# A change to a kernel

A Trainium2 kernel in raw Bass. Each change is traced through the code before it is run; then its result is given, and at the end why.

## The inputs

From the reference program:

~~~python
D_MODEL = 1024
BATCH = 1
SEQ = 1024
DEPTH = 1
DEC_BATCH = 8
DEC_SEQ = 1
PAST_LEN = 1024
PAGE_SIZE = 128
HEAD_DIM = 64
H_A = 8
KV_A = 2
G_A = H_A // KV_A
H_B = 8
WINDOW_A = 128
DILATIONS = ((128, 1), (512, 4), (2048, 16))
WINDOW_B = 2048
BLOCK = 128
BAND = 128
ROT_DIM = HEAD_DIM // 4
ROPE_THETA = 500000.0
Q_A = H_A * HEAD_DIM
K_A = KV_A * HEAD_DIM
Q_B = H_B * HEAD_DIM
D_MIX = Q_A + Q_B
D_IN = Q_A + 2 * K_A + 3 * Q_B
SPLITS = (Q_A, Q_A + K_A, Q_A + 2 * K_A, Q_A + 2 * K_A + Q_B, Q_A + 2 * K_A + 2 * Q_B)
PEER_HEADS = 8
PEER_QDIM = 256
N_KEYS = 128
N_EXPERTS = N_KEYS * N_KEYS
PEER_TOPK = 16
PEER_CHUNK = 128
EPS = 1e-6
kernel_name = 'hymba_swa_sink_dilated_peer_step'
_drawn_inputs = setup_inputs
def setup_inputs(seed: int = 0) -> dict:
    key = jax.random.key(seed)
    ks = jax.random.split(key, 17)
    nrm = lambda k, shape, scale: scale * jax.random.normal(k, shape, jnp.float32)
    w_a_buf = min(WINDOW_A, PAST_LEN)
    w_b_buf = min(WINDOW_B, PAST_LEN)
    return {
        'x_prompt': nrm(ks[0], (BATCH, SEQ, D_MODEL), 1.0),
        'x_sample': nrm(ks[1], (DEC_BATCH, DEC_SEQ, D_MODEL), 1.0),
        'cache_swa_kv': nrm(ks[2], (DEPTH, DEC_BATCH, w_a_buf, 2, KV_A, HEAD_DIM), 1.0),
        'cache_dil_kv': nrm(ks[3], (DEPTH, DEC_BATCH, w_b_buf, 2, H_B, HEAD_DIM), 1.0),
        'attn_norm': 1.0 + nrm(ks[4], (DEPTH, D_MODEL), 0.02),
        'w_in': nrm(ks[5], (DEPTH, D_MODEL, D_IN), D_MODEL ** -0.5),
        'sinks': nrm(ks[6], (DEPTH, H_A), 0.5),
        'out_norm_a': 1.0 + nrm(ks[7], (DEPTH, Q_A), 0.02),
        'out_norm_b': 1.0 + nrm(ks[8], (DEPTH, Q_B), 0.02),
        'w_out': nrm(ks[9], (DEPTH, D_MIX, D_MODEL), D_MIX ** -0.5),
        'ffn_norm': 1.0 + nrm(ks[10], (DEPTH, D_MODEL), 0.02),
        'peer_w_q': nrm(ks[11], (DEPTH, D_MODEL, PEER_HEADS * PEER_QDIM), D_MODEL ** -0.5),
        'peer_sub_keys': nrm(ks[12], (DEPTH, PEER_HEADS, 2, N_KEYS, PEER_QDIM // 2), (PEER_QDIM // 2) ** -0.5),
        'peer_u': nrm(ks[13], (DEPTH, N_EXPERTS, D_MODEL), D_MODEL ** -0.5),
        'peer_v': nrm(ks[14], (DEPTH, N_EXPERTS, D_MODEL), PEER_HEADS ** -0.5),
        'final_norm': 1.0 + nrm(ks[15], (D_MODEL,), 0.02),
    }
def setup_inputs(seed=0):
    import zlib
    import numpy as np
    out = dict(_drawn_inputs(seed))
    spreads = {}
    factors = {'sinks': 6.324,
     'out_norm_a': 10.429,
     'out_norm_b': 10.375,
     'ffn_norm': 10.481,
     'final_norm': 8.112}
    for name, (base, spread) in spreads.items():
        noise = np.random.default_rng([zlib.crc32(name.encode()), seed]).standard_normal(out[name].shape)
        drawn = base * np.exp(spread * noise) if base else spread * noise
        out[name] = jnp.asarray(drawn.astype(out[name].dtype))
    for name, factor in factors.items():
        out[name] = (out[name] * factor).astype(out[name].dtype)
    return out
~~~

## The kernel

This version passes the check below. Parts that the changes do not touch are left out, as marked.

~~~python
import math
from contextlib import ExitStack
import concourse.bass as bass
from concourse import mybir
F32 = mybir.dt.float32
U32 = mybir.dt.uint32
I32 = mybir.dt.int32
ALU = mybir.AluOpType
ACT = mybir.ActivationFunctionType
AX_X = mybir.AxisListType.X
P = 128
D = 1024
NT = 8
NS = 8
# ... lines 15 to 18 left out
KEYS = 128
# ... lines 20 to 29 left out
GROUPS = ((0,), (1, 2), (3, 4), (5, 6), (7, SAMPLE))
ORDER = tuple(t for g in GROUPS for t in g)
OI = {t: i for i, t in enumerate(ORDER)}
RING = 7
ROWS = 3
NEAR = 3
WIDE = 264
# ... lines 37 to 42 left out
EARLY = 1
HELD = [("kva", 0)] + [x for x in PARTS if x[0] not in ("kva", "kb")]
# ... lines 45 to 60 left out
def width_of(group):
    return sum(rows_of(t) for t in group)
def prompt_of(group):
    return tuple(t for t in group if t != SAMPLE)
def projection_stages(g):
    out, later = [], []
    def ripe(now):
        for item in [x for x in later if x[0] <= now]:
            out.append(item[1])
# ... lines 70 to 73 left out
    for c, half in PARTS:
        if c == CHUNKS[0] and half:
            out += [("xm", g, 0), ("xr", g, 0)]
        for t in GROUPS[g]:
            out.append(("z", (c, half), t))
            now += 1
            ripe(now)
            if half:
                later.append((now + 1, ("ze", c, t)))
# ... lines 83 to 121 left out
        after = first[i + 1] if i + 1 < len(first) else [None, None]
# ... lines 123 to 125 left out
def ranking_stages(g):
# ... lines 127 to 146 left out
    for h in range(HEADS):
        one, other = ranks(h), scores(h + 1) if h + 1 < HEADS else []
        while one or other:
            if len(one) >= len(other):
                out.append(one.pop(0))
            else:
                out.append(other.pop(0))
# ... lines 154 to 165 left out
PHASES.append((ranking_stages(LAST) + [(kind, 0, 0) for kind in ("sr0", "sr1", "sr2", "sr3", "sge", "sgd")],))
# ... lines 167 to 185 left out
def times_of(s):
# ... lines 187 to 191 left out
    if kind == "z":
        return (("PE", 1.9 if a[0] == "kva" else 3.6),)
    if kind == "ze":
        return (("ACT", 0.7),) + ((("DVE", 1.7),) if a != "vb" else ())
    if kind == "o":
        return (("PE", 7.2),)
    if kind == "r0":
        return (("DVE", 3.4),)
    return {
        "xq": (("ACT", 1.4),), "xg": (("DVE", 2.7),), "xm": (("PE", 2.6 * len(GROUPS[a] if kind == "xm" else ())),),
        "xr": (("DVE", 3.4),), "zt": (("PE", 0.5 if a == "kva" else 1.8),),
        "zv": (("ACT", 0.35 if a == "kva" else 0.65),),
        "s": (("PE", 0.8 if first else 0.6 + 0.25 * n),), "sm": (("DVE", 1.9 if first else 1.3 + 0.14 * n),),
        "se": (("ACT", 1.4 if first else 1.3 + 0.12 * n),), "p": (("PE", 0.9 if first else 0.8 + 0.4 * n),),
        "pe": (("ACT", 0.5 if first else 0.9 + 0.12 * n),), "v": (("PE", 0.7 if first else 0.7 + 0.3 * n),),
        "vd": (("DVE", 0.6),), "vo": (("ACT", 0.6),),
        "n1": (("ACT", 1.5),), "n2": (("DVE", 2.9),), "n3": (("ACT", 1.3),), "nt": (("PE", 3.3),), "ng": (("ACT", 2.4),),
        "ox": (("DVE", 1.35),), "os": (("ACT", 1.3),), "on": (("DVE", 2.9),), "oh": (("DVE", 1.4),),
        "ht": (("PE", 3.3),), "hv": (("ACT", 1.3),),
        "q": (("PE", 3.0 if len(group) == 1 else 4.0),), "qe": (("ACT", 0.4),), "k": (("PE", 0.45 * max(len(group), 2)),),
        "qt": (("PE", 0.7),), "qc": (("ACT", 0.4),),
        "ke": (("ACT", 0.4),), "r1": (("DVE", 2.4),), "r2": (("DVE", 2.0),), "r3": (("DVE", 2.1),),
        "ge": (("ACT", 0.3),), "gd": (("DVE", 0.9),),
        "sin": (("DVE", 2.2),), "smul": (("DVE", 2.7 if b == 0 else 1.6),), "ssc": (("PE", 1.6),),
        "ssm": (("DVE", 2.6),), "sse": (("ACT", 1.2),), "ssd": (("DVE", 1.5),), "spr": (("PE", 1.5),),
        "spe": (("ACT", 1.0),), "spv": (("PE", 2.4),), "sod": (("DVE", 2.0),), "sfo": (("PE", 1.8),),
# ... lines 218 to 220 left out
def merged(queues):
    queues = [list(q) for q in queues]
    spread = (1.0, SPREAD)
    def work(q):
        return sum(time for s in q for _, time in times_of(s))
    total = [work(q) for q in queues]
    out = []
    while any(queues):
        i = max((i for i, q in enumerate(queues) if q), key=lambda i: -(1.0 - work(queues[i]) / total[i]) * spread[i])
        out.append(queues[i].pop(0))
# ... lines 231 to 234 left out
def filled(first, second):
# ... lines 236 to 238 left out
        at = places_in(line)
        inputs.update({n: inputs_of(n, line, at) for n in range(len(line))})
    ends, free, next_ = ({}, {}), {}, [0, 0]
    def begin(i):
        n = next_[i]
        ready = max([ends[i][m] + HOP for m in known[i][n]], default=0.0)
        return max(ready, free.get(times_of(lines[i][n])[0][0], 0.0))
    while next_[0] < len(first) or next_[1] < len(second):
# ... lines 247 to 255 left out
        for on, time in times_of(lines[i][n]):
            now = free[on] = max(now, free.get(on, 0.0)) + time
        ends[i][n] = now
        next_[i] += 1
        out.append(lines[i][n])
# ... lines 261 to 263 left out
def inputs_of(n, stages, places):
# ... lines 265 to 268 left out
    def last(*kinds):
        return [m for m in range(n) if stages[m][0] in kinds][-1:]
    def items(k, back):
        before = [m for m in range(n) if stages[m][0] == k]
# ... lines 273 to 275 left out
    if kind == "z":
        return at("xg", b, 0) + last("ze") + ([] if early else last("sm") + last("ox"))
    if kind == "ze":
        return at("z", (a, 1), b) + last("zt") + at("xr", GROUP_OF[b], 0)
    if kind == "zt":
        if early:
            return at("ze", a, b) + last("zv")
        return at("ze", a, b) + items("zv", 2) + last("pe") + last("hv") + last("ng")
    if kind == "zv":
        return at("zt", a, b)
    if kind == "s":
        return (last("zv") + last("ze") if b == 0 else []) + items("sm", two) + items("vo", two) + last("ox")
    if kind == "sm":
        return at("s", a, b) + items("p", two) + (last("z") + last("nt") + last("ht") if b == 0 else [])
    if kind == "se":
        return at("sm", a, b)
    if kind == "p":
        return at("se", a, b) + items("pe", two) + (items("vo", 2) if a == 0 else []) + (last("zv") + last("hv") + last("ng") if b == 0 else [])
    if kind == "pe":
        return at("p", a, b) + items("v", two) + (last("z") if b == 0 else [])
# ... lines 296 to 301 left out
    if kind == "q":
        return last("hv") + last("ke") + last("vo")
    if kind == "qe":
        return at("q", a, b) + last("k")
    if kind == "qt":
        return at("qe", a, b)
    if kind == "qc":
        return at("qt", a, b) + last("k")
# ... lines 310 to 315 left out
    if kind == "ge":
        return last("r1")
    if kind == "gd":
        return at("ge", a, b)
    return {
        "xq": last("nt") + (last("v") if a % 2 else []), "xg": at("xq", a, 0),
        "xm": last("xq") + (last("vo") if a != EARLY else []), "xr": last("xm"),
        "n1": last("vo") + last("so") + last("p"), "n2": last("n1"), "n3": last("n2"), "nt": last("n3") + last("pe"),
        "ng": last("nt"), "o": last("ng") + last("ox") + last("sm"), "ox": last("o"), "os": last("ox") + last("nt"),
        "on": last("os"), "oh": last("on"), "ht": last("oh") + last("ng") + last("hv"), "hv": last("ht"),
        "sin": last("v") + last("oh") + last("n3"), "ssc": last("smul") + last("sm"), "ssm": last("ssc"), "sse": last("ssm"),
        "ssd": last("sse"), "spr": last("ssd") + last("ng"), "spe": last("spr"), "spv": last("spe"), "sod": last("spv"),
        "sfo": last("sod"), "so": last("sfo"), "sr0": last("ke"), "sge": last("sr1"), "sgd": last("sge"),
    }.get(kind, [])
def weights_of(n):
# ... lines 331 to 340 left out
    for chunk in chunks:
        if chunk in W_AT and W_AT[chunk][1]:
            b, i = W_AT[chunk]
            out.append(AT[user_of(W_LOADS[b][i - 1])])
    return out
def user_of(chunk):
    kind, g, part = chunk
    if kind == "in":
        return "z", part, GROUPS[max(g, EARLY)][-1]
    if kind == "out":
        return "o", GROUPS[g][-1], part[0]
    return "k", g, 2 * part + 1
BASE = [s for phase in PHASES for s in (filled(*phase) if phase[-1] == projection_stages(EARLY) else merged(phase))]
AT = places_in(BASE)
ENGINES = ("PE", "ACT", "DVE")
LINES = {"PE": ("weigh",), "ACT": ("gate", "diag", "seed", "final"), "DVE": ("weigh", "final", "dot")}
URGENT = {"gate": 0.4, "seed": 0.55, "diag": 0.5, "weigh": 0.6, "final": 0.7, "dot": 1.0}
PACE = 2.75
PE_BIAS = -1.0
# ... lines 360 to 365 stand in the diff
S_SETS = 4
class Planner:
    def __init__(self):
        self.on_pe = {}
        self.order = {e: [] for e in ENGINES}
        self.free = dict.fromkeys(ENGINES, 0.0)
        self.parts = {e: [(n, i, time) for n, s in enumerate(BASE) for i, (on, time) in enumerate(times_of(s)) if on == e]
                      for e in ENGINES}
        self.inputs = [inputs_of(n, BASE, AT) for n in range(len(BASE))]
        self.weights = [weights_of(n) for n in range(len(BASE))]
        self.frees = [m for x in self.weights for m in x]
        self.base = dict.fromkeys(ENGINES, 0)
        self.part_end, self.begins = {}, {}
        self.given = {}
        for n, s in enumerate(BASE):
            if s[0] == "r3":
                self.given.update({(t, s[2]): n for t in s[6]})
            if s[0] == "gd":
                self.given.update({("g", t, s[2]): n for t in GROUPS[s[1]]})
            if s[0] == "sgd":
                self.given[SAMPLE, 0] = n
        self.picks = {(e, k): self.pick_line(e, k) for e in ENGINES for k in LINES[e]}
        self.pick = dict.fromkeys(self.picks, 0)
        self.ends = {}
# ... lines 390 to 395 stand in the diff
        if s[0] == "ze" and s[1] in ("kb", "vb"):
            return 1.4 if s[1] == "vb" else 0.7
        if s[0] == "ht":
            return 1.4
        if s[0] in ("n1", "oh") and s[1] == 0:
            return 11.0
        if s[0] in ("smul", "spv"):
            return 0.9
        return 0.0
    def deadlines(self):
        self.by = []
        cost = [sum(time for on, time in times_of(s) if on != "ACT") for s in BASE]
        marks = [(self.given[0, 0], 0)]
        for t in ORDER[1:]:
            p = [p for p in range(PLACES) if pick_u(p) is not None and tile_of(pick_u(p)) == t][0]
            for h in range(HEADS if t != SAMPLE else 1):
                n = self.given[t, h]
                if n > marks[-1][0]:
                    marks.append((n, max(p + TOPK * h - 10, 1)))
        total = [sum(cost[:n + 1]) for n, _ in marks]
        i = 0
        self.by = [0.0] * (marks[0][0] + 1)
        while i + 1 < len(marks):
            j = max(range(i + 1, len(marks)), key=lambda j: (total[j] - total[i]) / (marks[j][1] - marks[i][1]))
            done = 0.0
            for n in range(marks[i][0] + 1, marks[j][0] + 1):
                done += cost[n]
                self.by.append(marks[i][1] + (marks[j][1] - marks[i][1]) * done / (total[j] - total[i]))
            i = j
        self.by += [PLACES] * (len(BASE) - len(self.by))
        for n, p in marks[1:]:
            reach = {n: 0.0}
            for m in range(n, -1, -1):
                if m in reach:
                    own = sum(time + HOP for _, time in times_of(BASE[m]))
# ... lines 431 to 434 left out
    def pick_line(self, e, k):
        places = [p for p in range(PLACES) if pick_u(p) is not None]
        finals = [final_at(p) for p in places if final_at(p) is not None]
        if k == "dot":
            return [("dot", p, 1.31) for p in places]
        if k == "weigh":
            return [("weigh", p, 1.85 if e == "PE" else 1.36) for p in places]
# ... lines 442 to 449 left out
    def ready_stage(self, e):
        if self.base[e] == len(self.parts[e]):
            return None
        n, i, _ = self.parts[e][self.base[e]]
# ... lines 454 to 473 left out
        if BASE[n][0] == "r3":
            for t in BASE[n][6]:
                if OI[t] >= SLOTS and ("fsum", ORDER[OI[t] - SLOTS]) not in self.ends:
# ... lines 477 to 481 left out
        if BASE[n][0] == "ox":
# ... lines 483 to 485 left out
            elif t >= ROWS:
                if ("frows", t - ROWS) not in self.ends:
                    return None
                ready = max(ready, self.ends["frows", t - ROWS] + 2 * FETCH)
        return ready
    def ready_pick(self, e, line):
        while self.pick[e, line] < len(self.picks[e, line]):
            kind, p, _ = self.picks[e, line][self.pick[e, line]]
            if kind == "dot":
                return self.landed.get(p)
            if kind == "gate":
                if ("dot", p) not in self.ends:
# ... lines 498 to 501 left out
                if self.on_pe[p] and u[0] == "f":
                    return max(self.ends["seed", p], self.ends["dot", p]) if ("seed", p) in self.ends else None
                return None if at is None else max(at, self.ends["dot", p])
            if kind == "seed":
                if p not in self.on_pe:
                    return None
                if not self.on_pe[p]:
                    self.pick[e, line] += 1
                    continue
# ... lines 511 to 514 left out
                if older and len([q for q in self.on_pe if self.on_pe[q] and q < p]) >= DIAGS:
                    if ("weigh", older[0]) not in self.ends:
                        return None
                    at = None if at is None else max(at, self.ends["weigh", older[0]])
                return at
            if kind == "fsum":
                mine = [q for q in range(PLACES) if pick_u(q) is not None and tile_of(pick_u(q)) == p]
                if any(("weigh", q) not in self.ends for q in mine):
                    return None
                return max(self.ends["weigh", q] for q in mine)
            if kind == "fsq":
                return self.ends.get(("fsum", p))
            if kind == "fscale":
                return self.ends.get(("fsq", p))
            if kind == "frows":
                return self.ends.get(("fscale", p))
            gate = self.ends.get(("gate", p))
            if gate is None:
                return None
            if self.on_pe[p] != (e == "PE" or kind == "diag"):
                self.pick[e, line] += 1
                continue
            if kind == "diag":
                return gate
            if e == "PE":
                t = tile_of(pick_u(p))
                if OI[t] and ("fsum", ORDER[OI[t] - 1]) not in self.ends:
                    return None
                free = self.ends["fsum", ORDER[OI[t] - 1]] if OI[t] else 0.0
                return max(free, self.ends["diag", p]) if ("diag", p) in self.ends else None
            return gate
        return None
    def share(self, p, at):
# ... lines 548 to 550 left out
        waits = {"PE": 0.5, "DVE": 0.0}
        for q in range(max(p - RING, 0), p):
            if q in self.on_pe and ("weigh", q) not in self.ends:
                waits["PE" if self.on_pe[q] else "DVE"] += 1.85 if self.on_pe[q] else 1.36
        for q in range(p, min(p + RING, PLACES)):
            if pick_u(q) is not None and ("dot", q) not in self.ends and self.landed.get(q, at + 1.0) <= at:
                waits["DVE"] += 1.31
        for e in waits:
            waits[e] += max(self.free[e], at)
# ... lines 560 to 562 left out
        self.on_pe[p] = waits["PE"] + PE_BIAS <= waits["DVE"]
    def send(self):
# ... lines 565 to 574 left out
        ready = max(ready, self.part_end[key] + (HOP if u[0] == "f" else 12.0))
        if self.sent < RING:
            if self.sent < len(HELD):
                last = AT["z", HELD[self.sent], GROUPS[EARLY][-1]]
                if (last, 0) not in self.part_end:
                    return False
                ready = max(ready, self.part_end[last, 0] + HOP)
        else:
            done = self.ends.get(("weigh", self.gathers[self.sent - RING]))
            if done is None:
                return False
            ready = max(ready, done + HOP)
        self.pool = ready + POOL
        if p % 40 == 20 and p < 80:
            self.others.append((ready, 11.0))
        for job in sorted(j for j in self.others if j[0] <= ready):
            self.dma = max(self.dma, job[0]) + job[1]
            self.others.remove(job)
        self.dma = max(self.dma, ready + 1.3) + (DMA8 if u[0] == "f" else DMA8 + 1.33)
# ... lines 594 to 599 stand in the diff
                pass
            best = None
            for e in ENGINES:
                stage = self.ready_stage(e)
                now = self.free[e]
                first = None
                if stage is not None:
                    n = self.parts[e][self.base[e]][0]
                    first = (max(now, stage), 0 if self.by[n] <= self.place() else 2, "stage")
                for line in LINES[e]:
                    pick = self.ready_pick(e, line)
                    if pick is not None:
                        other = (max(now, pick), URGENT[line], line)
                        first = other if first is None else min(first, other)
                if first is not None and (best is None or first[:2] < best[0][:2]):
                    best = (first, e)
# ... lines 616 to 621 stand in the diff
                self.begins.setdefault(n, at)
                self.part_end[n, i] = self.free[e] = at + time
                if i + 1 == len(times_of(BASE[n])):
                    us = self.transfers_of(n) + 2.6 * self.frees.count(n)
                    if us:
                        self.others.append((at + time + 0.5, us))
                self.order[e].append(("stage", n))
            else:
                kind, p, time = self.picks[e, what][self.pick[e, what]]
                if kind == "dot":
                    self.share(p, at + time + GATE_PE)
                if kind == "gate" and self.on_pe[p] and pick_u(p)[0] == "f":
                    time = GATE_PE
                self.pick[e, what] += 1
# ... lines 636 to 641 stand in the diff
        n = self.pick["DVE", "dot"]
        return self.picks["DVE", "dot"][n][1] if n < len(self.picks["DVE", "dot"]) else PLACES
    def engine_order(self, e):
        out, n = [], 0
        for kind, x in self.order[e]:
            if kind == "stage":
                out += [("stage", BASE[m]) for m in range(n, x + 1)]
                n = x + 1
            else:
                out.append((kind, x))
        return out + [("stage", s) for s in BASE[n:]]
    def in_time(self):
        at = [(self.part_end[n, len(times_of(s)) - 1], 0, n, ("stage", s)) for n, s in enumerate(BASE)]
        latest = 0.0
        for p in range(PLACES):
            latest = max(latest, self.ends.get(("dot", p), latest))
            at.append((latest, 1, p, ("place", p)))
        for t in ORDER:
            at.append((self.ends["frows", t], 2, t, ("final", t)))
            at.append((self.ends["frows", t] + RELOAD, 3, t, ("reload", t)))
# ... lines 662 to 666 left out
Z_ITEMS = [(s[1][0], s[2]) for s in BASE if s[0] == "z" and s[1][1]]
# ... lines 668 to 674 left out
PICKS = [p for p in range(PLACES) if pick_u(p) is not None]
ENTRY = {p: i for i, p in enumerate(PICKS)}
PE_PLACES = [p for p in PICKS if ON_PE[p]]
PE_ORD = {p: i for i, p in enumerate(PE_PLACES)}
# ... lines 679 to 681 left out
def pe_through(t):
    upto = [p for p in PE_PLACES if OI[tile_of(pick_u(p))] <= OI[t]]
    return len(upto), sum(tile_of(pick_u(p)) == t for p in upto)
def build(nc, x_all, xT_all, cache_swa, cache_dil, w_in, sinks, w_out, w_q, keys, peer_uv, ident, gain_cols,
          ffn_gain, final_gain, rope_cs, mask_b, mask_a, mask_sb, mask_sa, iota16, eye8, eye_tok, head_mask, h_rows,
          y_p, y_s, swa_p, dil_p, swa_s, dil_s):
    with ExitStack() as ctx:
        def sb(name, shape, dt=F32):
            return ctx.enter_context(nc.sbuf_tensor(name, shape, dt))
# ... lines 691 to 697 left out
        def scratch(name, shape):
            return nc.dram_tensor(name, shape, F32, kind="Internal").ap()
# ... lines 700 to 713 left out
        S = sb("S", [P, D + 256])
# ... lines 715 to 718 left out
        maskB = sb("maskB", [P, D])
        maskA = sb("maskA", [P, 256])
        hgain = sb("hgain", [P, D])
# ... lines 722 to 724 left out
        qTs = sb("qTs", [P, WIDE])
        qrow = sb("qrow", [P, 2 * KEYS])
# ... lines 727 to 730 left out
        idn = sb("idn", [P, P])
# ... lines 732 to 756 left out
        topif = sb("topif", [P, 2, 2, TOPK])
        cand = sb("cand", [P, 136])
        candv = sb("candv", [P, 2, TOPK])
        candp = sb("candp", [P, 2, TOPK], U32)
        candh = sb("candh", [P, 2, 2, TOPK], U32)
        candf = sb("candf", [P, 2, 2, TOPK])
        onehot = sb("onehot", [P, 2, TOPK, TOPK])
        sel = sb("sel", [P, 2, 2, TOPK])
        gsub = sb("gsub", [P, 3, TOPK])
        gexp = sb("gexp", [P, 3, TOPK])
        gsum = sb("gsum", [P, 3])
        dots = sb("dots", [P, RING])
        cube = sb("cube", [P, RING])
        half = sb("half", [P, RING])
        bent = sb("bent", [P, RING])
        wv = sb("wv", [P, RING])
        sidx = sb("sidx", [64, TOPK], U32)
        sgate = sb("sgate", [64, TOPK])
        idxT = sb("idxT", [P, NS], U32)
# ... lines 776 to 781 stand in the diff
        rest = wbuf[:, 2:4, :].rearrange("p b n -> p (b n)")
        PTf = PT[:, :, :].rearrange("p b n -> p (b n)")
        qTf = qT[:, :, :, :].rearrange("p s b n -> p (s b n)")
        zbuf = [o_all[:, 512 * i:512 * i + 512] for i in range(2)]
        early_zbuf = [hb[:, 1, 512 * i:512 * i + 512] for i in range(2)]
        xT_flat = {t: T[:, GROUP_OF[t] % 2, GROUPS[GROUP_OF[t]].index(t) * D:(GROUPS[GROUP_OF[t]].index(t) + 1) * D]
                   for t in range(NT)}
        xT_flat[SAMPLE] = xT8[:, :]
        xT = {t: x.rearrange("p (k n) -> p k n", k=KD) for t, x in xT_flat.items()}
        hT = [T[:, g % 2, 0:KD * width_of(group)].rearrange("p (k n) -> p k n", k=KD)
              for g, group in enumerate(GROUPS)]
        def squares_of(t):
            R = rows_of(t)
            if GROUP_OF[t] == EARLY:
                buf = hb[:, 2, :] if t == GROUPS[EARLY][0] else accs[:, 2, :]
                return buf.rearrange("p (k n) -> p k n", k=KD)
            buf = PTf if GROUPS[GROUP_OF[t]].index(t) % 2 and t != SAMPLE else S
            return buf[:, (D if t == SAMPLE else 0):(D if t == SAMPLE else 0) + KD * R].rearrange("p (k n) -> p k n", k=KD)
        def x2_of(t):
# ... lines 801 to 805 left out
        def sums_of(g, j):
            return (pA if g == EARLY else pM)[:, 2 * j:2 * j + 2]
# ... lines 808 to 847 left out
        acc = pb("acc", [P, D])
# ... lines 849 to 851 left out
        pA = pb("pA", [P, 512])
        c_in = sem("c_in")
        c2_in = sem("c2_in")
# ... lines 855 to 901 left out
        q_ev = sem("q_ev")
# ... lines 903 to 905 left out
        k_ev = sem("k_ev")
# ... lines 907 to 943 left out
        Z_UPTO = [sum(len(CHUNKS) * len(GROUPS[i]) for i in range(g + 1)) for g in range(len(GROUPS))]
        ZT_UPTO = [sum(4 * sum(t != SAMPLE for t in GROUPS[i]) for i in range(g + 1))
                   for g in range(len(GROUPS))]
        def stores_of(slot, x):
            return sum(ZBUF[y] % 2 == slot and (y[1] == SAMPLE or y[0] == "kb" or y == ("kva", NT - 1))
# ... lines 949 to 951 left out
        def _(sp):
            def chunk_of(part):
                c, half = part
                w = COLS[c][1]
                c0 = KD * sum(COLS[x][1] for x in CHUNKS[:CHUNKS.index(c)]) + 4 * w * half
# ... lines 957 to 981 left out
            for b in range(4):
                for i in range(len(W_LOADS[b]) - 1):
# ... lines 984 to 987 left out
                    next_load.setdefault(at, []).append((b, i + 1))
# ... lines 989 to 1027 left out
            def wait_zbuf(g):
                last = Z_ITEMS[Z_UPTO[g] - 1]
                for slot in range(2):
                    need(sp, zb_out[slot], 16 * stores_of(slot, last))
# ... lines 1032 to 1104 left out
            for dst, src in ((idn[:, :], ident), (gcol[:, :, :], gain_cols)):
# ... lines 1106 to 1115 left out
            for dst, src in ((maskB[:, :], mask_b), (maskA[:, :], mask_a), (sink[:, :], sinks.broadcast_to([P, HEADS])),
                             (hgain[:, :], ffn_gain.broadcast_to([P, D])), (iota[:, :], iota16),
                             (e8[:, :, :], eye8), (tok8[:, :], eye_tok), (hrow[:, :], h_rows), (fgain[:, :], final_gain.broadcast_to([P, D]))):
                sp.dma_start(dst, src).then_inc(c2_in, 16)
            for r in range(NS):
                sp.dma_start(s_sink[r * 8:r * 8 + 8, :], sinks.rearrange("a h -> h a")).then_inc(c2_in, 16)
# ... lines 1122 to 1124 left out
            for what, s in PLAN_SP:
                if what == "stage":
# ... lines 1127 to 1167 left out
                elif what == "final":
                    store_y(s)
                elif what == "reload":
# ... lines 1171 to 1184 left out
        def _(pool):
            def ring_slot_free(entry):
# ... lines 1187 to 1189 left out
                last = PICKS[entry - RING]
                if ON_PE[last]:
                    pool.wait_ge(v_pe, PE_ORD[last] + 1)
                else:
                    pool.wait_ge(v_dve, DVE_ORD[last] + 1)
# ... lines 1195 to 1210 left out
            for p in PICKS:
                u = pick_u(p)
                if u == ("s", 0):
                    pool.wait_ge(sx_in, 32 * HEADS)
                    pool.wait_ge(h_out, 16)
                    pool.wait_ge(c2_in, 16 * (9 + NS))
# ... lines 1217 to 1222 left out
        def _(pe):
            seen = {"ze": 0, "zv": 0, "ox": 0, "hv": 0, "ng": 0, "ke": 0, "sm": 0, "pe": 0, "vo": 0}
            def z(part, t):
# ... lines 1226 to 1245 left out
                for k in range(4):
                    m = pe.matmul((acc if g == EARLY else pS)[0:R, 512 * (i % 2):512 * (i % 2) + w],
                                  xT[t][:, 4 * half + k, :], weights[:, k * w:(k + 1) * w], start=(half == 0 and k == 0),
                                  stop=(half == 1 and k == 3), skip_group_check=True)
# ... lines 1250 to 1260 left out
            def z_transposes(c, t):
# ... lines 1262 to 1273 left out
                for b in range(1 if c == "kva" else 4):
                    m = pe.transpose(out[:, b * P:(b + 1) * P], src[:, b * P:(b + 1) * P], idn[:, :])
# ... lines 1276 to 1304 left out
            def prob_transposes(t, a):
# ... lines 1306 to 1311 left out
                if t == 0:
                    need(pe, a_o, A - 1)
                    pe.transpose(pT[:, 512 * par:512 * par + P], S[:, 640 * par:640 * par + P], idn[:, :])
                    pe.transpose(pT[:, 512 * par + P:512 * par + 2 * P], S[:, 640 * par + 256:640 * par + 384],
                                 idn[:, :]).then_inc(a_t, 1)
                    return
                need(pe, a_te, A)
                for k in range(blocks_of(t)):
                    pe.transpose(pT[:, k * P:(k + 1) * P], S[:, k * P:(k + 1) * P], idn[:, :])
                for k in range(2):
                    m = pe.transpose(pM[:, 256 + k * P:256 + (k + 1) * P], S[:, D + k * P:D + (k + 1) * P], idn[:, :])
# ... lines 1323 to 1340 left out
            def norm_transposes(t):
# ... lines 1342 to 1344 left out
                for k in range(KD):
                    m = pe.transpose(pT[:, k * P:k * P + R], S[0:R, k * P:(k + 1) * P], idn[0:R, 0:R])
# ... lines 1347 to 1360 left out
            def h_transposes(t):
# ... lines 1362 to 1365 left out
                for k in range(KD):
                    m = pe.transpose(pT[:, k * P:k * P + R], h_of(t)[:, k * P:(k + 1) * P], idn[0:R, 0:R])
                m.then_inc(h_t, 1)
            def queries(g, i):
# ... lines 1370 to 1373 left out
                if i == 0:
                    pe.wait_ge(h_T, sum(len(x) for x in GROUPS[:g + 1]))
                    pe.wait_ge(a_o, HEADS)
                need(pe, k_ev, n)
                for k in range(KD):
                    m = pe.matmul(pA[:, 0:width_of(GROUPS[g])], wbuf[:, b, k * 256 + i % 2 * P:k * 256 + (i % 2 + 1) * P],
                                  hT[g][:, k, :], start=(k == 0), stop=(k == KD - 1))
                m.then_inc(q_mm, 1)
            def first_queries(h):
                b, j = W_AT["q", 0, h]
                pe.wait_ge(wt_in[b], 16 * (j + 1))
                if h == 0:
                    pe.wait_ge(h_T, len(GROUPS[0]))
                    pe.wait_ge(a_o, HEADS)
                need(pe, k_ev, 2 * h)
                for k in range(KD):
                    m = pe.matmul(pA[:, 0:256], hT[0][:, k, :], wbuf[:, b, k * 256:(k + 1) * 256],
                                  start=(k == 0), stop=(k == KD - 1))
                m.then_inc(q_mm, 2)
            def first_query_transposes(h):
                pe.wait_ge(q_row, h + 1)
                for side in range(2):
                    m = pe.transpose(pA[:, 256 + P * side:256 + P * (side + 1)], qrow[:, P * side:P * (side + 1)], idn[:, :])
                m.then_inc(q_t, 1)
            def first_key_scores(h):
                pe.wait_ge(keys_in[h % 2], 16 * (h // 2 + 1))
                pe.wait_ge(q_ev, 2 * h + 2)
                for side in range(2):
                    m = pe.matmul(pA[:, KEYS * side:KEYS * (side + 1)], qTs[:, P * side:P * (side + 1)],
                                  keysT[:, h % 2, side, :], start=True, stop=True)
                m.then_inc(k_mm, 2)
            def key_scores(g, i):
                n = 16 * g + i
                head = i // 2
                if i % 2 == 0:
                    pe.wait_ge(keys_in[head % 2], 16 * (HEADS // 2 * g + head // 2 + 1))
                pe.wait_ge(q_ev, n + 1)
                for t in GROUPS[g]:
                    s, R = PLACE_IN_GROUP[t], rows_of(t)
                    m = pe.matmul(pA[0:R, s * P:(s + 1) * P], qTs[:, columns(t)], keysT[:, head % 2, i % 2, :], start=True, stop=True)
                m.then_inc(k_mm, 1)
            def sample_scores():
                pe.wait_ge(s_mul, NS)
                need(pe, a_max, seen["sm"])
                pe.transpose(pS[0:64, 0:P], s_sc[:, 0, :], idn[:, :])
                pe.transpose(pS[0:64, P:2 * P], s_sc[:, 1, :], idn[:, :])
                pe.transpose(pS[0:64, 256:264], s_scn[0:8, 0, :], idn[0:8, 0:8])
                pe.transpose(pS[0:64, 512:640], s_sc[:, 2, :], idn[:, :])
                pe.transpose(pS[0:64, 640:648], s_scn[0:8, 1, :], idn[0:8, 0:8]).then_inc(s_sT, 1)
            def sample_probs():
                pe.wait_ge(s_prob, 1)
                need(pe, n_T, seen["ng"])
                i64 = idn[0:64, 0:64]
# ... lines 1427 to 1431 left out
            def sample_pv(r):
                c = slice(64 * r, 64 * r + 64)
                last = r == NS - 1
# ... lines 1435 to 1440 left out
                pe.matmul(pS[0:64, 0:512], s_pT[:, 1, c], s_v[r][:, 1, :], start=False, stop=last)
                pe.matmul(pS[0:64, 512:640], s_pT[:, 2, c], s_vA[r], start=False, stop=last).then_inc(s_pv, 1)
            def sample_fold():
                pe.wait_ge(s_dg, 1)
                pe.wait_ge(c2_in, 16 * (9 + NS))
                for half in range(2):
                    m = pe.matmul(pT[0:8, half * 512:(half + 1) * 512], tok8[:, :],
                                  s_od[:, half * 512:(half + 1) * 512], start=True, stop=True)
                m.then_inc(s_fold, 1)
            def weigh(p):
                u, entry = pick_u(p), ENTRY[p]
                t = tile_of(u)
                upto, own = pe_through(t)
                first, last = PE_ORD[p] == upto - own, PE_ORD[p] == upto - 1
                if first:
                    if PE_ORD[p] == 0:
                        pe.wait_ge(z_ev, Z_UPTO[EARLY])
                    need(pe, f_acc, OI[t])
                pe.wait_ge(d_set, PE_ORD[p] + 1)
                if u[0] == "s":
                    w, R = wz[:, u[1], :], NS
                else:
                    w, R = diag[:, PE_ORD[p] % DIAGS, :], P
                for side in range(2):
                    m = pe.matmul(acc[0:R, side * 512:(side + 1) * 512], w,
# ... lines 1466 to 1472 stand in the diff
                kind = s[0]
                if kind == "xm":
                    square_sums(s[1])
                elif kind == "z":
                    z(s[1], s[2])
                elif kind == "zt":
                    z_transposes(s[1], s[2])
                elif kind == "s":
                    scores(s[1], s[2])
                elif kind == "p":
                    prob_transposes(s[1], s[2])
                elif kind == "v":
                    values(s[1], s[2])
                elif kind == "nt":
                    norm_transposes(s[1])
                elif kind == "o":
                    out_projection(s[1], s[2])
                elif kind == "ht":
                    h_transposes(s[1])
# ... lines 1492 to 1512 left out
        def _(act):
            seen = {"z": 0, "nt": 0, "s": 0, "v": 0, "p": 0, "r1": 0}
            def copy(out, in_, scale=1.0):
                return act.activation(out, in_, ACT.Copy, scale=scale)
# ... lines 1517 to 1523 left out
            def z_out(c, t):
                i, R, w = ZI[c, t], rows_of(t), COLS[c][1]
                src = (acc if GROUP_OF[t] == EARLY else pS)[0:R, 512 * (i % 2):512 * (i % 2) + w]
# ... lines 1527 to 1529 left out
                if c == "vb" and t != SAMPLE:
                    copy(VB[:, t, :], src, g).then_inc(z_ev, 1)
# ... lines 1532 to 1535 left out
                need(act, zt_mm, sum(x in ZT for x in older))
                need(act, zb_out[j % 2], 16 * sum(
                    (x[1] == SAMPLE or x[0] == "kb" or x == ("kva", NT - 1)) and ZBUF[x] % 2 == j % 2 for x in older))
                if c == "qa":
                    copy(dst[0:R, :].rearrange("p (b a d) -> p a b d", a=2, b=4),
                         src.rearrange("p (a b d) -> p a b d", a=2, b=4), g).then_inc(z_ev, 1)
                elif c == "kva" and t != SAMPLE:
                    if t >= NEAR:
                        need(act, a_pv, seen["v"])
                    copy(vA[:, t % NEAR, :], src[:, P:256], g)
                    copy(dst[:, 0:P], src[:, 0:P], g).then_inc(z_ev, 1)
                else:
                    copy(dst[0:R, 0:w], src, g).then_inc(z_ev, 1)
            def z_transposed(c, t):
                i = ZT[c, t]
                act.wait_ge(zt_mm, i + 1)
                if c == "kva":
                    if t >= NEAR:
                        need(act, a_s, seen["s"])
                    copy(kTA[:, t % NEAR, :], turned_at(c, t)[:, 0:P]).then_inc(zt_ev, 1)
# ... lines 1556 to 1563 left out
                copy(out, turned_at(c, t).rearrange("p (b n) -> p b n", b=4)).then_inc(zt_ev, 1)
# ... lines 1565 to 1574 left out
            def probs_out(t, a):
# ... lines 1576 to 1579 left out
                if t == 0:
                    need(act, a_pv, A - 1)
                    copy(PT[:, 5 * par:5 * par + 2, :], pT[:, 512 * par:512 * par + 256].rearrange(
# ... lines 1583 to 1585 left out
                for b0, b1 in halves_of(blocks_of(t)):
                    copy(PT[:, b0:b1, :], pT[:, b0 * P:b1 * P].rearrange("p (b n) -> p b n", b=b1 - b0))
                copy(PT[:, 8:10, :], pM[:, 256:512].rearrange("p (b n) -> p b n", b=2)).then_inc(a_te, 1)
            def head_out(t, a):
# ... lines 1590 to 1599 left out
                copy(o_all[:, 512 + p * P + par * HD:512 + p * P + par * HD + HD], src[:, 0:64], arden[:, b, 0:1])
                copy(o_all[:, p * HD + par * 256:p * HD + par * 256 + HD], src[:, 64:128],
# ... lines 1602 to 1612 left out
            def norm_scale(t):
# ... lines 1614 to 1616 left out
                for half in range(2):
                    c = slice(512 * half, 512 * half + 512)
                    m = copy(S[0:R, c], o_all[0:R, c], rsn[0:R, half:half + 1])
                m.then_inc(n_s, 1)
            def norm_gain(t):
                g, R = GROUP_OF[t], rows_of(t)
                act.wait_ge(n_t, OI[t] + 1)
                for k in range(KD):
                    m = copy(hT[g][:, k, columns(t)], pT[:, k * P:k * P + R], gcol[:, 1, k:k + 1])
# ... lines 1626 to 1629 left out
                need(act, n_t, seen["nt"])
                act.activation(S[0:R, 0:D], x2_of(t), ACT.Square, accum_out=ssh[0:R, 0:1]).then_inc(o_sq, 1)
            def h_transposed(t):
                g, R = GROUP_OF[t], rows_of(t)
                act.wait_ge(h_t, OI[t] + 1)
                for half in range(2):
                    m = copy(hT[g][:, 4 * half:4 * half + 4, columns(t)],
                             pT[:, 512 * half:512 * half + 512].rearrange("p (b n) -> p b n", b=4)[:, :, 0:R])
                m.then_inc(h_T, 1)
            def query_out(g, i):
                n = 16 * g + i
                act.wait_ge(q_mm, n + 1)
                need(act, k_mm, n)
                w = width_of(GROUPS[g])
                copy(qTs[:, 0:w], pA[:, 0:w]).then_inc(q_ev, 1)
            def first_rows_out(h):
                act.wait_ge(q_mm, 2 * h + 2)
                need(act, q_t, h)
                copy(qrow[:, :], pA[:, 0:256]).then_inc(q_row, 1)
            def first_queries_out(h):
                act.wait_ge(q_t, h + 1)
                need(act, k_mm, 2 * h)
                copy(qTs[:, 0:256], pA[:, 256:512]).then_inc(q_ev, 2)
            def first_scores_out(h):
                act.wait_ge(k_mm, 2 * h + 2)
                need(act, r_top, h - 1)
                slot = 2 * h % SC_SLOTS
                copy(sc[:, slot:slot + 2, 0:P], pA[:, 0:256].rearrange("p (s n) -> p s n", s=2)).then_inc(k_ev, 2)
            def scores_out(g, i):
                n = 16 * g + i
                act.wait_ge(k_mm, n + 1)
                need(act, r_top, n // 2 - 1)
                slot = n % SC_SLOTS
                full = P * len(prompt_of(GROUPS[g]))
                m = copy(sc[:, slot, 0:full], pA[:, 0:full])
                if SAMPLE in GROUPS[g]:
                    m = copy(s_rows[:, KEYS * i:KEYS * (i + 1)], pA[0:NS, full:full + P])
                m.then_inc(k_ev, 1)
            def gate_exp(g, h):
                act.wait_ge(r_sub, seen["r1"])
                n = len(prompt_of(GROUPS[g]))
                act.activation(gexp[:, 0:n, :], gsub[:, 0:n, :], ACT.Exp).then_inc(r_exp, 1)
            def sample_gate_exp():
                act.wait_ge(sr_sub, 1)
                act.activation(gexp[0:64, 1, :], gsub[0:64, 1, :], ACT.Exp).then_inc(sr_exp, 1)
# ... lines 1675 to 1679 left out
            def sample_pT():
                act.wait_ge(s_bT, 1)
                act.wait_ge(s_zero, 1)
                for k in range(3):
                    copy(s_pT[:, k, :].rearrange("p (r x) -> p r x", x=72)[:, :, 0:8],
                         pT[:, 64 * k:64 * k + 64].rearrange("p (r x) -> p r x", x=8))
                copy(s_pTn[0:8, :, :], pT[0:8, 192:320].rearrange("p (s n) -> p s n", s=2)).then_inc(s_bTe, 1)
# ... lines 1687 to 1694 left out
            def seed(p):
# ... lines 1696 to 1699 left out
                copy(diag[:, i % DIAGS, :], idn[:, :], g)
            def pick_gate(p):
# ... lines 1702 to 1707 left out
                if not seeded:
                    copy(half[:, c], x, gate_of(u))
# ... lines 1710 to 1714 left out
            def spread(p):
# ... lines 1716 to 1718 left out
                if u[0] == "s":
                    if u[1] == 0:
                        act.wait_ge(c2_in, 16 * (9 + NS))
                    copy(wz[:, u[1], :], e8[:, u[1], :], w).then_inc(d_set, 1)
                    return
                copy(diag[:, i % DIAGS, :], diag[:, i % DIAGS, :], w).then_inc(d_set, 1)
# ... lines 1725 to 1729 left out
            for what, s in PLAN_OF["ACT"]:
                if what != "stage":
                    {"gate": pick_gate, "seed": seed, "diag": spread, "fsq": final_squares}[what](s)
                    continue
# ... lines 1734 to 1777 left out
        def _(dve):
# ... lines 1779 to 1832 left out
            def maxima(t, a):
                A, par, h = 8 * t + a, a % 2, a // 2 + 4 * (a % 2)
                b = par if t == 0 else 0
                if A == 0:
                    dve.wait_ge(c2_in, 16 * (9 + NS))
# ... lines 1838 to 1843 left out
                if t == 0:
                    need(dve, a_t, A - 1)
                    base = 640 * par
                    dve.tensor_tensor_reduce(S[:, base:base + P], pS[:, 512 * par:512 * par + P], maskB[:, 7 * P:],
# ... lines 1848 to 1850 left out
                else:
                    need(dve, a_t, A)
                    n = blocks_of(t) * P
                    dve.tensor_tensor_reduce(S[:, 0:n], pS[:, 0:n], maskB[:, D - n:], 0.125, NEG, ALU.add, ALU.max,
# ... lines 1855 to 1886 left out
            def h_rows(t):
# ... lines 1888 to 1891 left out
                dve.scalar_tensor_tensor(h_of(t), x2_of(t), rsh[0:R, 0:1], hgain[0:R, :], ALU.mult,
# ... lines 1893 to 2046 left out
            def dot(p):
# ... lines 2048 to 2059 left out
                dve.wait_ge(g_w, e + 1)
                D_()
                dve.scalar_tensor_tensor(accs[:, t % ROWS, :], uv_ring[:, e % RING, D:2 * D], wv[:, e % RING:e % RING + 1],
                                         accs[:, t % ROWS, :], ALU.mult, ALU.add).then_inc(v_dve, 1)
            def final_sum(t):
                i, R = OI[t], rows_of(t)
                upto, own = pe_through(t)
                if t == SAMPLE:
                    dve.wait_ge(x_in[i % ROWS], 16 * (i // ROWS + 1))
                dve.wait_ge(v_pe, upto)
                D_()
                dve.tensor_tensor(accs[0:R, i % ROWS, :], accs[0:R, i % ROWS, :], acc[0:R, :], ALU.add).then_inc(f_acc, 1)
            def final_scale(t):
                i, R = OI[t], rows_of(t)
                dve.wait_ge(f_sq, i + 1)
                rsqrt(rsf[0:R, :], ssf[0:R, :], D, R, 1)
            def final_rows(t):
                i, R = OI[t], rows_of(t)
                D_()
# ... lines 2079 to 2084 stand in the diff
                if what != "stage":
                    of_picks[what](s)
                    continue
                kind = s[0]
                if kind == "xg":
                    x_gain(s[1])
                elif kind == "xr":
                    x_scale(s[1])
                elif kind == "ze":
                    rope(s[1], s[2])
                elif kind == "sm":
                    maxima(s[1], s[2])
                elif kind == "vd":
                    denominators(s[1], s[2])
                elif kind == "n2":
                    norm(s[1])
                elif kind == "ox":
                    residual(s[1])
                elif kind == "on":
# ... lines 2104 to 2140 left out
def tables(np):
# ... lines 2142 to 2145 left out
    def log_count(dist, branches):
        c = sum(((dist >= 0) & (dist <= w) & (dist % d == 0)).astype(np.int64) for w, d in branches)
# ... lines 2148 to 2157 left out
    mask_sa = np.concatenate([np.zeros((64, P)), new], axis=1)
# ... lines 2159 to 2173 left out
def kernel(x_prompt, x_sample, cache_swa_kv, cache_dil_kv, attn_norm, w_in, sinks, out_norm_a, out_norm_b,
# ... lines 2175 to 2203 left out
    for name in _INS:
        a = np.ascontiguousarray(arrays[name])
        feeds[f"in_{name}"] = a
        args.append(nc.dram_tensor(f"in_{name}", a.shape, mybir.dt.from_np(a.dtype), kind="ExternalInput").ap())
    for name, shape in _OUTS:
        args.append(nc.dram_tensor(f"out_{name}", shape, F32, kind="ExternalOutput").ap())
    build(nc, *args)
    r = run_bass_kernel_spmd(nc, [feeds], core_ids=[0]).results[0]
    got = [np.asarray(r[f"out_{name}"]) for name, _ in _OUTS]
# ... lines 2213 to 2215 left out
~~~

## The check

Each version is built for the chip and then run in the instruction-level simulator with its race detector on. The run must end, and the outputs must be finite and agree with the reference within bounds. A version can fail by a data race, a semaphore race, a deadlock, NaN or inf, wrong values, a read of memory that it has not written, or a refusal by the build. The simulator fills memory that was never written with NaN and refuses most reads of bytes that still belong to an earlier tile.

## Change 1, to the kernel above

~~~diff
--- before.py
+++ after.py
@@ -360,6 +360,7 @@
 RELOAD = 8.0
 GATE_PE, GATE_DVE = 1.15, 1.45
 DIAGS = 6
+SPELL, BUSY, FILL, WARM_ONE = 3.4, 2.2, 0.8, 0.43
 DMA8 = 2.55
 POOL = 1.4
 FETCH = 12.0
@@ -390,6 +391,7 @@
         self.landed, self.sent, self.dma, self.pool = {}, 0, 0.0, 0.0
         self.gathers = [p for p in range(PLACES) if pick_u(p) is not None]
         self.others = []
+        self.spells = []
         self.deadlines()
     def transfers_of(self, n):
         s = BASE[n]
@@ -594,6 +596,13 @@
         self.landed[p] = self.dma + 1.6
         self.sent += 1
         return True
+    def warm_up(self, at):
+        gap = at - self.free["PE"]
+        recent = sum(min(b, at) - max(a, at - SPELL) for a, b in self.spells[-40:] if b > at - SPELL)
+        n = int(min(BUSY - recent, FILL * gap) / WARM_ONE)
+        if ("dot", 0) in self.ends and n > 0:
+            self.order["PE"].append(("warm", n))
+            self.spells.append((self.free["PE"], self.free["PE"] + n * WARM_ONE))
     def plan(self):
         while True:
             while self.send():
@@ -616,6 +625,9 @@
             if best is None:
                 break
             (at, _, what), e = best
+            if e == "PE":
+                self.warm_up(at)
+                begun = at
             if what == "stage":
                 n, i, time = self.parts[e][self.base[e]]
                 self.base[e] += 1
@@ -636,6 +648,8 @@
                 self.ends[kind, p] = at + time + HOP
                 self.free[e] = at + time
                 self.order[e].append((kind, p))
+            if e == "PE":
+                self.spells.append((begun, self.free[e]))
         assert self.sent == len(self.gathers) and all(self.base[e] == len(self.parts[e]) for e in ENGINES)
         return self.on_pe
     def place(self):
@@ -776,6 +790,7 @@
         gateT = sb("gateT", [P, NS])
         wz = sb("wz", [P, NS, 8])
         ones = sb("ones", [P, 2])
+        zeros = sb("zeros", [P, 96])
         s_sink = sb("s_sink", [64, 1])
         s_small = sb("s_small", [64, 9])
         rtmp = onehot[:, 0, :, :].rearrange("p a b -> p (a b)").rearrange("p (i n) -> p i n", i=4)
@@ -1466,7 +1481,18 @@
                                   uv_ring[:, entry % RING, D + side * 512:D + (side + 1) * 512],
                                   start=first, stop=last, skip_group_check=True)
                 m.then_inc(v_pe, 1)
+                open_sum[0] = not last
+            open_sum = [False]
+            def warm(n):
+                if not open_sum[0]:
+                    return
+                pe.wait_ge(c2_in, 16 * (9 + NS))
+                for _ in range(n):
+                    pe.matmul(acc[0:96, 0:256], zeros[:, :], maskB[:, 0:256], start=False, stop=False, skip_group_check=True)
             for what, s in PLAN_OF["PE"]:
+                if what == "warm":
+                    warm(s)
+                    continue
                 if what == "weigh":
                     weigh(s)
                     continue
@@ -2079,6 +2105,7 @@
                 dve.scalar_tensor_tensor(accs[0:R, i % ROWS, :], accs[0:R, i % ROWS, :], rsf[0:R, 0:1], fgain[0:R, :],
                                          ALU.mult, ALU.mult).then_inc(f_y, 1)
             dve.memset(ss[:, :], 1.0)
+            dve.memset(zeros[:, :], 0.0)
             dve.memset(ones[:, :], 1.0).then_inc(x_rs, 1)
             of_picks = {"dot": dot, "weigh": weigh, "fsum": final_sum, "fscale": final_scale, "frows": final_rows}
             for what, s in PLAN_OF["DVE"]:
~~~

### Trace

1. The hunks, in order.
   - The constants `SPELL, BUSY, FILL, WARM_ONE` are added.
   - `Planner` gains the list `spells`.
   - `warm_up(at)` may append `("warm", n)` to `order["PE"]`.
   - `plan` calls it before a PE item, keeps `begun`, and afterwards appends a spell.
   - A new SBUF tensor `zeros` is [128, 96] fp32, 384 bytes per partition.
   - `weigh` sets `open_sum[0] = not last`. `warm(n)` waits `c2_in` and issues n matmuls into `acc[0:96, 0:256]` with `zeros` stationary and `maskB[:, 0:256]` moving, `start=False`. The PE loop dispatches "warm".
   - DVE gains `dve.memset(zeros[:, :], 0.0)` ahead of the `ones` memset.

2. Does the planner still run and keep its order? `begun = at` is set only under `e == "PE"` and read only under the same test, with `e` unchanged in between. `warm_up` does not alter `free["PE"]`, so later choices of stages and picks stay as before. With a gap of 2 us and recent 0, n = int(min(2.2, 1.6) / 0.43) = 3. With recent 2.2 or with gap 0, n is at most 0 and nothing is appended. In `engine_order` a kind other than "stage" reaches `out.append((kind, x))`, so the warm entry keeps its position and leaves the stage counter n untouched. The PE loop tests "warm" before its fall-through to stages and continues. The other engines' lists get no warm entry, because only `order["PE"]` receives one.

3. Names in the build. `weigh` refers to `open_sum`, assigned after its def but before the loop that calls it, in the same enclosing function, so the closure resolves. It is a one-element list, so assignment into it needs no nonlocal.

4. When does a warm matmul execute? `if not open_sum[0]: return` leaves only points between a non-last weigh of a tile and that tile's last weigh. For a tile with k PE picks: after pick 0 the flag is True; after a middle pick True; after pick k-1 `last` holds and it is False. With k = 1 the flag never becomes True. Before the first weigh it is False.

5. Can warm write `acc` while DVE reads it? `final_sum(t)` does `dve.wait_ge(v_pe, upto)` and then reads `acc[0:R, :]`, with `.then_inc(f_acc, 1)`. The next tile's first weigh does `need(pe, f_acc, OI[t])`, and every warm of that tile comes after that weigh on PE. The reader of this tile waits for the last weigh, which follows all its warms; the Trainium skill states that MATMULs start and complete in program order. Bank 0 of `acc` is therefore shared with no reader during warm.

6. ACT also reads `acc`, in `z_out` for the EARLY group. The first weigh of all has `pe.wait_ge(z_ev, Z_UPTO[EARLY])`, and warm follows it, so those evacuations are complete. The early z matmuls are earlier PE work behind the same wait.

7. Does the extra matmul spoil the partial sum? With `start=False` it clears no bits. The first weigh wrote 128 partitions and both 512-column halves, so bits over [0:96, 0:256] are set and the matmul adds. The addend is the sum over 128 rows of 0 × maskB, which is zero for finite maskB. A later weigh has `start=first` = False and adds on. `stop=False` has no effect on the data.

8. The sample tile: weigh writes `acc[0:8]` with `start=first`, whose region is quadrant 0 of each bank. A warm then writes partitions 0 to 95. Partitions 0-7 receive +0. Partitions 8-31 and quadrants 1 and 2 receive +0 or a zero overwrite, but `final_sum` reads only `acc[0:R]` with R = 8 there, and `pe_through` places SAMPLE last in ORDER, so no later tile needs them. Prompt tiles before it wrote those bytes, so nothing unwritten is added either.

9. Is 0 × maskB finite? Columns 0:256 hold the distant part. `log_count` forms an integer count that can be 0, and the line mapping 0 to a value is left out, as is the value of NEG. If -inf were stored there, on a chip the product would be NaN and spread to every prompt tile. The printed `maxima` uses NEG as the seed of its `ALU.max`, and the name suggests a large negative finite fill; no printed line shows an infinity. This stays the residual risk.

10. Is maskB landed? Nine `dma_start`s plus NS = 8 sink loads increment `c2_in` by 16, total 272, and warm waits 16 * 17 = 272, the full count. The Trainium skill says only the full increment means all data landed; waiting for the sum of all loads meets that. A deadlock question: DVE's `maxima` with A == 0 already waits the same value, and any weigh depends on a gate from tile 0's picks, which depends on that stage. So at warm time the semaphore is already at its value.

11. Who writes `zeros` before PE reads it? The DVE memset carries no increment. It comes before the `ones` memset, which increments `x_rs`, and long before any dot. A PE warm follows a weigh with `pe.wait_ge(d_set, PE_ORD[p] + 1)`; `d_set` comes from ACT `spread`, behind a gate that needs a DVE dot. VectorE is stated to be strict FIFO, and a held or drained instruction lies between: `D_()` appears ahead of DVE work throughout. The bytes have landed, and the order reaches PE by a chain through DVE and ACT semaphores. The waits inside `pick_gate` are left out; they are needed by the passing gate arithmetic itself.

12. Operand rules. The stationary operand is 128 × 96, the moving one 128 × 256 fp32, the output 96 × 256 × 4 B = 1024 bytes per partition, inside one 2 KiB bank, starting at partition 0. M = 96 covers three whole quadrants. PE reads SBUF and writes PSUM only. `skip_group_check=True` matches the weighs around it.

13. Later writers of maskB: none is printed, and `maxima` of every later tile reads it. Two readers of `maskB`, which lies in SBUF, do not conflict. SBUF growth is 384 bytes and the total cannot be formed from the printed lines.

14. Weighing: no fault is met on the printed lines. The riskiest new access is the write to `acc` in the middle of an open sum; it is closed by `open_sum[0] = not last` together with `need(pe, f_acc, OI[t])`, and its value by the zero stationary operand. What could still break it is a non-finite entry in maskB or a full SBUF. The forecast is that the version passes.

Verdict before the run: it passes the check (chance of passing: 84 in 100).

### Result

The version passed the check. It also gave the right result on a Trainium2 chip.

## Why change 1 passed

A near version failed with a data race:

~~~text
PsumBankConflict: PSUM bank conflict (core 0): Activation READ(pA) and the earlier PE WRITE(pA) both use PSUM bank 7, partitions 0-31, and nothing orders them: the earlier instruction is PE instruction #295 and engine Activation is only synchronized with PE instructions through #292.
Prior Instruction I-5199 :  PE Matmult out=[dt.float32@pA_set+256:[[512, 128], [1, 256]]] in=[dt.float32@hgain_set:[[1024, 128], [1, 256]], dt.float32@idn_set:[[128, 128], [1, 128]]] start_tensor_calc=True stop_tensor_calc=True tile_size=(128, 128) tile_position=(0, 0) 
[cut]
~~~

From that version to this one:

~~~diff
--- before.py
+++ after.py
@@ -791,4 +791,5 @@
         wz = sb("wz", [P, NS, 8])
         ones = sb("ones", [P, 2])
+        zeros = sb("zeros", [P, 96])
         s_sink = sb("s_sink", [64, 1])
         s_small = sb("s_small", [64, 9])
@@ -1408,5 +1409,5 @@
                 pe.wait_ge(q_row, h + 1)
                 for side in range(2):
-                    m = pe.transpose(pA[:, P * side:P * (side + 1)], qrow[:, P * side:P * (side + 1)], idn[:, :])
+                    m = pe.transpose(pA[:, 256 + P * side:256 + P * (side + 1)], qrow[:, P * side:P * (side + 1)], idn[:, :])
                 m.then_inc(q_t, 1)
             def first_key_scores(h):
@@ -1481,8 +1482,12 @@
                                   start=first, stop=last, skip_group_check=True)
                 m.then_inc(v_pe, 1)
+                open_sum[0] = not last
+            open_sum = [False]
             def warm(n):
+                if not open_sum[0]:
+                    return
                 pe.wait_ge(c2_in, 16 * (9 + NS))
                 for _ in range(n):
-                    pe.matmul(pA[:, 256:512], idn[:, :], hgain[:, 0:256], start=True, stop=True, skip_group_check=True)
+                    pe.matmul(acc[0:96, 0:256], zeros[:, :], maskB[:, 0:256], start=False, stop=False, skip_group_check=True)
             for what, s in PLAN_OF["PE"]:
                 if what == "warm":
@@ -1671,5 +1676,5 @@
                 act.wait_ge(q_t, h + 1)
                 need(act, k_mm, 2 * h)
-                copy(qTs[:, 0:256], pA[:, 0:256]).then_inc(q_ev, 2)
+                copy(qTs[:, 0:256], pA[:, 256:512]).then_inc(q_ev, 2)
             def first_scores_out(h):
                 act.wait_ge(k_mm, 2 * h + 2)
@@ -2101,4 +2106,5 @@
                                          ALU.mult, ALU.mult).then_inc(f_y, 1)
             dve.memset(ss[:, :], 1.0)
+            dve.memset(zeros[:, :], 0.0)
             dve.memset(ones[:, :], 1.0).then_inc(x_rs, 1)
             of_picks = {"dot": dot, "weigh": weigh, "fsum": final_sum, "fscale": final_scale, "frows": final_rows}
~~~

The easiest place to break is the PSUM bank that `warm` writes, because its matmuls carry no `.then_inc`. Here a reader on another engine is ordered after them by waiting for a later PE matmul that increments.

The near version wrote `pA[:, 256:512]` from `idn` and `hgain` at any planned point. The message names exactly that Matmult as the earlier instruction. It is PE #295, while Activation was synchronized only through #292, and both use bank 7. The ACT instruction is not printed. It is likely one of the copies out of `pA`, whose semaphore came from a PE instruction before the warm one. Using different columns did not help: the Trainium skill puts the conflict at bank × quadrant.

Here the target is `acc`, and `if not open_sum[0]: return` limits it to the time between a non-last weigh and the tile's last weigh. On the far side, `final_sum` waits `dve.wait_ge(v_pe, upto)`, and the last weigh follows every warm on PE. On the near side, `need(pe, f_acc, OI[t])` holds the first weigh until the previous sum is read, and `pe.wait_ge(z_ev, Z_UPTO[EARLY])` covers ACT's early reads.

The open sum stays right because `zeros` is the stationary operand and `start=False` clears no bits, so zero is added.

The trace in hindsight. Steps 4 to 6 decided it.

Step 8: "`pe_through` places SAMPLE last in ORDER" is false only in naming `pe_through`; SAMPLE is last in `ORDER` because `GROUPS` ends in `(7, SAMPLE)`.

Step 9: "spread to every prompt tile" is false; only a sum with a warm inside is reached, in partitions 0-95 and columns 0-255, and the sample's sum could be one.

Step 11: "`D_()` appears ahead of DVE work throughout" is false; the three start-up memsets print none.

Step 12: "96 × 256 × 4 B = 1024 bytes per partition" is false as written; the 1024 bytes per partition are 256 × 4 B, and its conclusion of one bank holds.

Step 9 guessed at finite `maskB`, since the mapping line is left out. Step 11 rested on unseen `pick_gate` waits and an unprinted `D_`. The pass settles that the SBUF fits and that the simulator finds no race on `zeros`. It settles finite `maskB` columns if any warm matmul ran.

To carry over. When filler matmuls that raise no semaphore are added, check every other engine that touches the PSUM bank × quadrant they write: its later accesses must be ordered after the filler, for example by waiting for a later PE matmul that increments, and the filler must start only after earlier readers are done. If the bank holds an open sum, check also that the filler adds zero and clears no bits.
